# A change to a kernel

A Trainium2 kernel in Tile. Each change is traced through the code before it is run; then its result is given, and at the end why.

## The inputs

From the reference program:

~~~python
D_MODEL = 1024
BATCH = 1
SEQ = 256
DEPTH = 2
D_MIX = D_MODEL
S5_WIDTH = D_MIX // 4
S5_GROUP = 16
S5_NGROUPS = S5_WIDTH // S5_GROUP
S5_STATE = 64
SSD_WIDTH = (3 * D_MIX) // 8
SSD_HEADDIM = 64
SSD_HEADS = SSD_WIDTH // SSD_HEADDIM
SSD_NGROUPS = 2
SSD_STATE = 128
SSD_CHUNK = 128
GDN_WIDTH = D_MIX - S5_WIDTH - SSD_WIDTH
GDN_HEADDIM = 64
GDN_HEADS = GDN_WIDTH // GDN_HEADDIM
GDN_CHUNK = 64
CONV_K = 4
D_FF = 3584
N_EXPERTS = 8
TOP_K = 2
N_DENSE = (DEPTH + 1) // 2
N_MOE = DEPTH // 2
EPS = 1e-6
SSD_CONV_DIM = SSD_WIDTH + 2 * SSD_NGROUPS * SSD_STATE
GDN_CONV_DIM = 3 * GDN_WIDTH
IN_SIZES = (S5_WIDTH, SSD_WIDTH, SSD_CONV_DIM, SSD_HEADS, GDN_CONV_DIM, GDN_WIDTH, GDN_HEADS, GDN_HEADS)
D_IN_PROJ = sum(IN_SIZES)
IN_SPLITS = tuple(sum(IN_SIZES[:i + 1]) for i in range(len(IN_SIZES) - 1))
kernel_name = "hymba_s5_ssd_gdn_moe_trunk"
_first_inputs = setup_inputs
_narrow_inputs = setup_inputs
~~~

The reference program's inputs, by name, type and shape:

~~~text
x: float32 [1, 256, 1024]
norm_mix: float32 [2, 1024]
w_in: float32 [2, 1024, 3090]
w_out: float32 [2, 1024, 1024]
s5_a_re: float32 [2, 16, 64]
s5_a_im: float32 [2, 16, 64]
s5_b_re: float32 [2, 16, 64, 16]
s5_b_im: float32 [2, 16, 64, 16]
s5_c_re: float32 [2, 16, 16, 64]
s5_c_im: float32 [2, 16, 16, 64]
s5_d: float32 [2, 16, 16]
s5_log_step: float32 [2, 16]
s5_w_glu: float32 [2, 256, 256]
s5_norm: float32 [2, 256]
ssd_conv_w: float32 [2, 4, 896]
ssd_conv_b: float32 [2, 896]
ssd_dt_bias: float32 [2, 6]
ssd_a_log: float32 [2, 6]
ssd_d: float32 [2, 6]
ssd_norm: float32 [2, 384]
gdn_conv_w: float32 [2, 4, 1152]
gdn_a_log: float32 [2, 6]
gdn_dt_bias: float32 [2, 6]
gdn_norm: float32 [2, 64]
norm_ffn: float32 [2, 1024]
ff_w_gate: float32 [1, 1024, 3584]
ff_w_up: float32 [1, 1024, 3584]
ff_w_down: float32 [1, 3584, 1024]
moe_router: float32 [1, 1024, 8]
moe_w_gate: float32 [1, 8, 1024, 3584]
moe_w_up: float32 [1, 8, 1024, 3584]
moe_w_down: float32 [1, 8, 3584, 1024]
norm_final: float32 [1024]
~~~

## The kernel

This version passes the check below. Parts that the changes do not touch are left out, as marked.

~~~python
import math
from contextlib import ExitStack, contextmanager
import concourse.bass as bass
import concourse.tile as tile
from concourse import mybir
from concourse._compat import with_exitstack
F32 = mybir.dt.float32
F32R = mybir.dt.float32r
BF = mybir.dt.bfloat16
I32 = mybir.dt.int32
U8 = mybir.dt.uint8
AF = mybir.ActivationFunctionType
OP = mybir.AluOpType
AX = mybir.AxisListType
EPS = 1e-6
D = 1024
S = 256
# ... lines 18 to 35 left out
def tile_hymba_trunk(ctx: ExitStack, tc: tile.TileContext, p: dict, out: bass.AP):
    nc = tc.nc
    const = ctx.enter_context(tc.tile_pool(name="const", bufs=1))
# ... lines 39 to 41 left out
    cur = {}
    class act:
        @staticmethod
        def tile(shape, dt, **kw):
            return cur['p'].tile(shape, dt, **kw)
# ... lines 47 to 54 left out
    def using(pool):
        old = cur['p']
        cur['p'] = pool
        yield
        cur['p'] = old
    @contextmanager
    def stage_pool(name, words, bufs, side="left"):
# ... lines 62 to 68 left out
    V, A, G, T = nc.vector, nc.scalar, nc.gpsimd, nc.tensor
    def ps(tag, name, shape=(128, 512), dt=F32):
        return psum.tile(list(shape), dt, tag=tag, name=name, bufs={"P": 2, "S": 2, "G": 4}[tag])
    col_i = act.tile([128, 128], I32, name="col_i")
    G.iota(col_i, pattern=[[1, 128]], base=0, channel_multiplier=0)
    row_i = act.tile([128, 128], I32, name="row_i")
    G.iota(row_i, pattern=[[0, 128]], base=0, channel_multiplier=1)
    ident = const.tile([128, 128], F32, name="ident")
    V.tensor_tensor(out=ident, in0=col_i, in1=row_i, op=OP.is_equal)
# ... lines 78 to 81 left out
    V.tensor_tensor(out=up_inc, in0=col_i, in1=row_i, op=OP.is_ge)
    lo_str = const.tile([128, 128], F32, name="lo_str")
    V.tensor_tensor(out=lo_str, in0=col_i, in1=row_i, op=OP.is_lt)
    neg_bf = const.tile([128, 128], BF, name="neg_bf")
    V.tensor_scalar(out=neg_bf, in0=lo_str, scalar1=-1e30, scalar2=None, op0=OP.mult)
    iota_f = const.tile([128, 128], F32, name="iota_f")
    V.tensor_scalar(out=iota_f, in0=col_i, scalar1=1, scalar2=None, op0=OP.add)
# ... lines 89 to 95 left out
    V.tensor_tensor(out=xr_i, in0=col_i, in1=row_i, op=OP.bitwise_xor)
    up_str = act.tile([128, 128], I32, name="up_str")
    V.tensor_tensor(out=up_str, in0=col_i, in1=row_i, op=OP.is_gt)
# ... lines 99 to 103 left out
        V.tensor_scalar(out=t_i, in0=xr_i, scalar1=lv, scalar2=None, op0=OP.logical_shift_right)
        V.tensor_scalar(out=t_i, in0=t_i, scalar1=1, scalar2=None, op0=OP.is_equal)
        V.tensor_tensor(out=m, in0=t_i, in1=up_str, op=OP.mult)
        lmask[b] = m
    X = const.tile([128, 2, D], F32, name="X")
# ... lines 109 to 146 left out
        V.tensor_scalar(out=half2, in0=par2[:, :72], scalar1=0.5, scalar2=None, op0=OP.mult)
        columns(rows1, par1[:, 32:114], 82)
        V.tensor_scalar(out=half1[:, 32:112], in0=par1[:, 32:112], scalar1=0.5, scalar2=None, op0=OP.mult)
        V.tensor_scalar(out=half1[:, 112:114], in0=par1[:, 112:114], scalar1=4.0, scalar2=None, op0=OP.mult)
        V.tensor_tensor(out=wr, in0=wr, in1=bc(par1[:, 24:32], NE), op=OP.mult)
# ... lines 152 to 158 left out
    def load(src, k, n, more=None, parts=1):
        slot = cur['ring'][cur['pos'] % len(cur['ring'])]
# ... lines 161 to 172 left out
    def stage(src, on=V):
# ... lines 174 to 182 left out
        A.activation(out=h, in_=src, func=AF.Copy)
        on.tensor_tensor(out=l, in0=src, in1=h.bitcast(F32), op=OP.subtract)
# ... lines 185 to 187 left out
        T.matmul(o, lhsT=lh, rhs=rh, start=start, stop=False)
        T.matmul(o, lhsT=lh, rhs=rl, start=False, stop=False)
        T.matmul(o, lhsT=ll, rhs=rh, start=False, stop=stop)
# ... lines 191 to 193 left out
        V.tensor_scalar(out=y.bitcast(I32), in0=a.bitcast(I32), scalar1=-0.5, scalar2=float(0x5f3759df),
                        op0=OP.mult, op1=OP.add)
        for _ in range(3):
# ... lines 197 to 200 left out
    def exact_exp(o, x, t, q):
        MG = 12582912.0
        V.tensor_scalar(out=t, in0=x, scalar1=1.0 / math.log(2.0), scalar2=MG, op0=OP.mult, op1=OP.add)
        V.tensor_scalar(out=t, in0=t, scalar1=-MG, scalar2=-126.0, op0=OP.add, op1=OP.max)
        V.tensor_scalar(out=t, in0=t, scalar1=127.0, scalar2=None, op0=OP.min)
        c1 = 0.693359375
        V.scalar_tensor_tensor(out=q, in0=t, scalar=-c1, in1=x, op0=OP.mult, op1=OP.add)
        V.scalar_tensor_tensor(out=q, in0=t, scalar=c1 - math.log(2.0), in1=q, op0=OP.mult, op1=OP.add)
        V.tensor_scalar(out=q, in0=q, scalar1=-0.36, scalar2=0.36, op0=OP.max, op1=OP.min)
        V.tensor_scalar(out=o, in0=q, scalar1=1.0 / 40320, scalar2=None, op0=OP.mult)
        for c in (5040, 720, 120, 24, 6, 2, 1):
            V.scalar_tensor_tensor(out=o, in0=o, scalar=1.0 / c, in1=q, op0=OP.add, op1=OP.mult)
        V.tensor_scalar(out=t.bitcast(I32), in0=t, scalar1=127.0, scalar2=2.0 ** 23, op0=OP.add, op1=OP.mult)
        V.scalar_tensor_tensor(out=o, in0=o, scalar=1.0, in1=t, op0=OP.add, op1=OP.mult)
# ... lines 215 to 217 left out
            j = act.tile([128, 512], F32, name="sqj", bufs=1)
            A.activation(out=j, in_=X[:, n, f * 512:f * 512 + 512], func=AF.Square, accum_out=ss[:, f:f + 1])
        a = act.tile([128, 1], F32, name=f"ms{n}")
        V.tensor_tensor(out=a, in0=ss[:, 0:1], in1=ss[:, 1:2], op=OP.add)
        V.tensor_scalar(out=a, in0=a, scalar1=1.0 / D, scalar2=EPS, op0=OP.mult, op1=OP.add)
# ... lines 223 to 227 left out
                j = act.tile([128, 512], F32, name="sqj", bufs=1)
                A.activation(out=j, in_=X[:, n, f * 512:f * 512 + 512], func=AF.Square, accum_out=ss[:, n, f:f + 1])
        a = (pool or act).tile([128, 2], F32, name="msr")
        V.tensor_tensor(out=a, in0=ss[:, :, 0], in1=ss[:, :, 1], op=OP.add)
        V.tensor_scalar(out=a, in0=a, scalar1=1.0 / D, scalar2=EPS, op0=OP.mult, op1=OP.add)
        return a, rsqrt(a, [128, 2], "xr", pool)
    def along(r, pool):
        pb = ps("G", "prb")
# ... lines 236 to 238 left out
        A.activation(out=rB, in_=pb[:, 0:S], func=AF.Copy)
# ... lines 240 to 251 left out
                pt = ps("G", "pthT")
# ... lines 253 to 276 left out
    def s5_small():
# ... lines 278 to 281 left out
        are, aim = par3[:, 0:16], par3[:, 16:32]
# ... lines 283 to 288 left out
        V.tensor_tensor(out=ang, in0=aim, in1=stp, op=OP.mult)
        MG = 12582912.0
        V.tensor_scalar(out=tmp, in0=ang, scalar1=1.0 / (2 * math.pi), scalar2=MG, op0=OP.mult, op1=OP.add)
        V.tensor_scalar(out=tmp, in0=tmp, scalar1=-MG, scalar2=None, op0=OP.add)
        c1 = 6.28125
        c2 = 0.0019350051879882812
# ... lines 295 to 298 left out
        V.tensor_scalar(out=ang, in0=ang, scalar1=PI_, scalar2=-PI_, op0=OP.min, op1=OP.max)
        V.scalar_tensor_tensor(out=tmp2, in0=ang, scalar=-1.0, in1=ang, op0=OP.mult, op1=OP.max)
        V.tensor_scalar(out=tmp2, in0=tmp2, scalar1=-1.0, scalar2=math.pi / 2, op0=OP.mult, op1=OP.add)
        A.activation(out=sn, in_=ang, func=AF.Sin)
        A.activation(out=cs, in_=tmp2, func=AF.Sin)
        ex = t16("ex")
        V.tensor_tensor(out=ex, in0=are, in1=stp, op=OP.mult)
        exact_exp(mag, ex, t16("ext"), t16("exq"))
        V.tensor_tensor(out=s5m4, in0=mag, in1=mag, op=OP.mult)
        V.tensor_tensor(out=s5m4, in0=s5m4, in1=s5m4, op=OP.mult)
        V.memset(s5pre[:, 0, :], 1.0)
        V.memset(s5pim[:, 0, :], 0.0)
        V.tensor_tensor(out=s5pre[:, 1, :], in0=mag, in1=cs, op=OP.mult)
        V.tensor_tensor(out=s5pim[:, 1, :], in0=mag, in1=sn, op=OP.mult)
        V.tensor_tensor(out=den, in0=are, in1=are, op=OP.mult)
        V.tensor_tensor(out=tmp, in0=aim, in1=aim, op=OP.mult)
        V.tensor_tensor(out=den, in0=den, in1=tmp, op=OP.add)
        V.reciprocal(out=den, in_=den)
        fre, fim = s5f[:, 0, :], s5f[:, 1, :]
        V.scalar_tensor_tensor(out=fre, in0=s5pre[:, 1, :], scalar=-1.0, in1=are, op0=OP.add, op1=OP.mult)
        V.tensor_tensor(out=tmp, in0=s5pim[:, 1, :], in1=aim, op=OP.mult)
        V.tensor_tensor(out=fre, in0=fre, in1=tmp, op=OP.add)
        V.tensor_tensor(out=fre, in0=fre, in1=den, op=OP.mult)
# ... lines 322 to 340 left out
        prev = (cs, sn)
        for k in range(1, 8):
# ... lines 343 to 350 left out
            prev = (c, s)
    def s5_prep(l, keep, ET, EB, EC, tag="S"):
# ... lines 353 to 364 left out
        rs = keep.tile([128, 8, 64], F32, name="rs")
# ... lines 366 to 419 left out
        for q in range(2):
            for g in range(2):
                r_ = slice(64 * g, 64 * g + 64)
                A.activation(out=cm[r_, q, :, 1:5, 16 * g:16 * g + 16], in_=cd[r_, q], func=AF.Copy)
                A.activation(out=cm[r_, q, :, 0, 16 * g:16 * g + 16], in_=cT[r_, q], func=AF.Copy,
                             scale=1.0 if q == 0 else -1.0)
# ... lines 426 to 445 left out
    def conv(src, rB, wcols, bias, dst, half=True):
# ... lines 447 to 449 left out
        acc = act.tile([128, S], F32, name="cacc", tag="cacc", bufs=2)
# ... lines 451 to 474 left out
    def proj_tok(src, hT, n_cols, tag, more=None):
        pts = [ps(tag, f"ptok{n}") for n in range(2)]
        for k4 in range(2):
            raw = load(src[512 * k4:512 * k4 + 512, :], 4, n_cols,
                       None if more is None else more[512 * k4:512 * k4 + 512, :])
            for k2 in range(2):
                w3 = stage(raw[:, 2 * k2:2 * k2 + 2, :])
                for n in range(2):
                    for kk in range(2):
                        k = 4 * k4 + 2 * k2 + kk
                        mm3(pts[n][:, :n_cols], tuple(h[:, k, n * 128:n * 128 + 128] for h in hT),
                            tuple(w[:, kk, :] for w in w3), k == 0, k == 7)
        return pts
    @contextmanager
    def s5scope(l):
# ... lines 490 to 492 left out
        with scope(f"s5w{l}", "right") as keep:
            with scope("s5p", "right"):
                *_, w = s5_prep(l, keep, *[{'G': G, 'V': V}[x] for x in S5E])
# ... lines 496 to 503 left out
    def layer_mix(l, pm):
# ... lines 505 to 538 left out
        mark('gate', l)
# ... lines 540 to 542 left out
        for n in range(2):
# ... lines 544 to 546 left out
            A.activation(out=beta[:, n, :], in_=ptz[n][:, 384:390], func=AF.Tanh, scale=rhal[n])
            thz = act.tile([128, 384], F32, name="thz", tag="tz", bufs=1)
            A.activation(out=thz, in_=ptz[n][:, 0:384], func=AF.Tanh, scale=rhal[n])
# ... lines 550 to 554 left out
        for q in range(5):
            wdth = 256 if q < 4 else 128
            raw = load(win[:, C_QKV + 256 * q:C_QKV + 256 * q + wdth], 8, wdth)
            pp = ps("G", "pqkv")
            proj_ch(raw, hT, pp)
            for c in range(wdth // 128):
                ch = 2 * q + c
                conv(pp[:, c * 256:c * 256 + 256], rB, gcols(ch), None, qkv_dst[ch], not SIL[l])
# ... lines 563 to 569 left out
        A.activation(out=e_, in_=e_, func=AF.Exp, scale=-1.0)
# ... lines 571 to 623 left out
        with scope("late", "right"):
# ... lines 625 to 744 left out
            def gdn_out(n):
# ... lines 746 to 751 left out
                V.tensor_reduce(out=mo, in_=tq, axis=AX.X, op=OP.add)
# ... lines 753 to 763 left out
                A.activation(out=mh, in_=v3, func=AF.Identity, scale=half1[:, 112 + l:113 + l])
# ... lines 765 to 810 left out
            with using(pm):
# ... lines 812 to 819 left out
                for c0, wdth, ch0 in ((C_B, 256, 3), (C_C, 256, 5), (C_XS, 256, 0), (C_XS + 256, 128, 2)):
                    raw = load(win[:, c0:c0 + wdth], 8, wdth)
                    pp = ps("P", "pxbc")
                    proj_ch(raw, hT, pp)
                    for c in range(wdth // 128):
                        ch = ch0 + c
                        conv(pp[:, c * 256:c * 256 + 256], rB, scols(ch), half1[:, 88 + l * 7 + ch:89 + l * 7 + ch], dst[ch])
# ... lines 827 to 829 left out
                for n in range(2):
                    tz = act.tile([128, 384], F32, name="tz", tag="tz", bufs=1)
                    A.activation(out=tz, in_=ptz[n][:, 0:384], func=AF.Tanh, scale=rhal[n])
                    V.scalar_tensor_tensor(out=zs_[:, n, :], in0=tz, scalar=1.0, in1=ptz[n][:, 0:384], op0=OP.add, op1=OP.mult)
            with using(pm):
                hscope.__exit__(None, None, None)
            mark('s5p', l)
            with s5scope(l) as s5w:
                mark('s5c', l)
                with scope("s5x", "right") if l == 0 else using(x5):
                    UV = act.tile([128, 8, 64], F32, name="UV", tag="UV")
                    puv = ps("S", "puv")
                    for b in range(4):
                        for i in range(4):
                            T.matmul(puv.rearrange("p (c i j) -> p c i j", c=2, i=4)[32 * b:32 * b + 32, :, i, :],
                                     lhsT=ident[:, 32 * i:32 * i + 32], rhs=UC[:, :, b, :], start=True, stop=True,
                                     tile_position=(0, 32 * b))
# ... lines 847 to 851 left out
                    rc, rs_ = (s5w[x].rearrange("p t j -> p (t j)") for x in ('rc', 'rs'))
# ... lines 853 to 889 left out
                    A.activation(out=y2, in_=y2, func=AF.Tanh, scale=math.sqrt(2.0 / math.pi))
# ... lines 891 to 894 left out
                    for i in range(4):
                        for b in range(4):
                            T.matmul(pyc.rearrange("p (c b j) -> p c b j", c=2, b=4)[32 * i:32 * i + 32, :, b, :],
                                     lhsT=ident[:, 32 * b:32 * b + 32], rhs=g2[:, i::4, :], start=True, stop=True,
                                     tile_position=(0, 32 * i))
# ... lines 900 to 907 left out
                    A.activation(out=tg, in_=pgl, func=AF.Tanh, scale=0.25)
# ... lines 909 to 940 left out
            with scope("ssd"):
                xdt = [act.tile([128, 6, 64], F32, name=f"xdt{n}") for n in range(2)]
                xD = [act.tile([128, 6, 64], F32, name=f"xD{n}") for n in range(2)]
                for n in range(2):
                    px = ps("P", "px")
                    for j in range(3):
                        T.transpose(px[:, j * 128:j * 128 + 128], xT[:, j, n * 128:n * 128 + 128], ident)
                    px3 = px[:, 0:384].rearrange("p (h d) -> p h d", h=6)
# ... lines 949 to 986 left out
                ms = act.tile([128, 4], F32, name="ms")
                for n in range(2):
# ... lines 989 to 1002 left out
                    V.tensor_reduce(out=ms[:, 2 * n:2 * n + 2], in_=tq.rearrange("p (g h) d -> p g (h d)", g=2), axis=AX.X, op=OP.add)
                if raw_x:
                    ge = act.tile([128, 2], F32, name="ge")
                    V.tensor_scalar(out=ge, in0=xa, scalar1=4 * EPS, scalar2=None, op0=OP.mult)
                    V.scalar_tensor_tensor(out=ms.rearrange("p (n g) -> p n g", n=2), in0=ms.rearrange("p (n g) -> p n g", n=2),
                                           scalar=1.0 / 192, in1=bc(ge, 2), op0=OP.mult, op1=OP.add)
                else:
                    V.tensor_scalar(out=ms, in0=ms, scalar1=1.0 / 192, scalar2=4 * EPS, op0=OP.mult, op1=OP.add)
                fs = rsqrt(ms, [128, 4], "fs")
                for n in range(2):
# ... lines 1013 to 1017 left out
                    for j in range(3):
# ... lines 1019 to 1021 left out
                        A.activation(out=mh, in_=src, func=AF.Identity, scale=wc)
# ... lines 1023 to 1029 left out
        accs = [[ps("SP"[n], f"acc{n}{f}") for f in range(2)] for n in range(2)]
        staged = {}
        seq = tuple(range(8))
        raw = {}
        for i, k in enumerate(seq):
            if k not in raw:
                two = k + 1 < 8 and i + 1 < 8 and seq[i + 1] == k + 1
                r = load(wo[128 * k:128 * k + (256 if two else 128), :], 2 if two else 1, 1024)
                for j in range(1 + two):
                    raw[k + j] = r[:, j:j + 1, :]
            staged[k] = stage(raw[k])
            if i < 5:
                order = [(k, n, f) for n in range(2) for f in range(2)]
            elif i == 7:
                order = [(kk, n, f) for n in range(2) for f in range(2) for kk in seq[5:]] if FF[0] else \
                    [(kk, n, f) for n in range(2) for kk in seq[5:] for f in range(2)]
            else:
                continue
            for kk, n, f in order:
                mx = (m5h[:, kk], m5l[:, kk]) if kk < 2 else [(mixs if kk < 5 else mixg)[:, q, (kk - 2) % 3] for q in range(2)]
                mm3(accs[n][f], tuple(m[:, n * 128:n * 128 + 128] for m in mx),
                    tuple(w[:, 0, f * 512:f * 512 + 512] for w in staged[kk]), kk == seq[0], kk == seq[7])
        mark('xadd', l)
        for n in range(2):
            for f in range(2):
                xs = X[:, n, f * 512:f * 512 + 512]
                V.tensor_tensor(out=xs, in0=xs, in1=accs[n][f], op=OP.add)
        mark(None, l)
    def ffn_dense(hT, pt, beside):
        wg, wu, wd = p['ff_w_gate'][0], p['ff_w_up'][0], p['ff_w_down'][0]
        accs = [[ps("PS"[n], f"acc{n}{f}") for f in range(2)] for n in range(2)]
        for m in range(7):
            gh = act.tile([128, 4, S], F32R, name="gh", bufs=2)
            glo = act.tile([128, 4, S], F32R, name="glo", bufs=2)
            for hf in range(2):
                pg, pu = ps("G", "pfg"), ps("G", "pfu")
                pgu = [(pp, load(w[:, m * 512 + hf * 256:m * 512 + hf * 256 + 256], 8, 256)) for pp, w in ((pg, wg), (pu, wu))]
                if FF[2] and m + hf == 0:
                    w3s = [stage(w, on=on) for (_, w), on in zip(pgu, ({0: (V, V), 1: (V, G), 2: (G, G), 3: (G, V)}[FF[3]]))]
                    for q, c, kh in ((0, 0, 0), (1, 0, 0), (0, 0, 1), (0, 1, 0), (0, 1, 1), (1, 0, 1), (1, 1, 0), (1, 1, 1)):
                        for k in range(4 * kh, 4 * kh + 4):
                            mm3(pgu[q][0][:, 256 * c:256 * c + 256], tuple(w[:, k, c * 128:c * 128 + 128] for w in w3s[q]),
                                tuple(h[:, k, :] for h in hT), k == 0, k == 7)
                else:
                    for pp, w in pgu:
                        proj_ch(w, hT, pp)
                if m + hf == 0:
                    with tc.high_priority(offset=FF[5]):
                        with using(pt):
                            _, r = rows_rstd()
# ... lines 1080 to 1085 left out
                hh = gh[:, hf * 2:hf * 2 + 2, :].rearrange("p c s -> p (c s)")
                hl = glo[:, hf * 2:hf * 2 + 2, :].rearrange("p c s -> p (c s)")
# ... lines 1088 to 1092 left out
            for c2 in range(2):
                w3.append(stage(load(wd[m * 512 + c2 * 256:m * 512 + c2 * 256 + 256, :], 2, 1024)))
                if m < 6:
                    order = [(c2 * 2 + cc, n, f) for cc in range(2) for n in range(2) for f in range(2)]
                elif FF[1]:
                    order = [(c, n, f) for n in range(2) for f in range(2) for c in range(4)] if c2 else ()
                else:
                    order = [(c, n, f) for n in range(2) for c in range(4) for f in range(2)] if c2 else ()
# ... lines 1101 to 1104 left out
        for n in range(2):
            for f in range(2):
                xs = X[:, n, f * 512:f * 512 + 512]
                V.scalar_tensor_tensor(out=xs, in0=accs[n][f], scalar=r[:, n:n + 1], in1=xs, op0=OP.mult, op1=OP.add)
    def route(cw, rk, cnt, r):
        caps = act.tile([1, 8], F32, name="caps")
        G.memset(caps, 64.0)
        for e in range(NE):
            if len(GROUPS[e]) > 1:
                G.memset(caps[:, e:e + 1], float(sum(n for _, n in GROUPS[e])))
# ... lines 1115 to 1117 left out
        for n in range(2):
            xT = act.tile([128, 2, 4, 128], F32, name="xT", bufs=2)
            for k4 in range(2):
                pt = ps("G", "ptxT")
                for kk in range(4):
                    k = k4 * 4 + kk
                    T.transpose(pt[:, kk * 128:kk * 128 + 128], X[:, n, k * 128:k * 128 + 128], ident)
                o = xT[:, k4].rearrange("p k s -> p (k s)")
                if k4:
# ... lines 1127 to 1131 left out
        with ExitStack() as st:
            if MO:
                st.enter_context(tc.issue_after(la.ins)), st.enter_context(tc.issue_after(lv.ins))
            _, rr = rows_rstd()
# ... lines 1136 to 1148 left out
        V.tensor_reduce(out=ng, in_=gt, axis=AX.X, op=OP.add)
# ... lines 1150 to 1160 left out
        def rest():
# ... lines 1162 to 1167 left out
            V.tensor_reduce(out=cnt[:, 8:9], in_=over, axis=AX.X, op=OP.max)
# ... lines 1169 to 1175 left out
            V.tensor_reduce(out=den, in_=cw, axis=AX.X, op=OP.add)
            V.reciprocal(out=den, in_=den)
            V.tensor_tensor(out=den, in0=den, in1=r, op=OP.mult)
            V.tensor_tensor(out=cw, in0=cw, in1=bc(den, 8), op=OP.mult)
        return rest
    FEW = 32
# ... lines 1182 to 1191 stand in the diff
        c_ = sum(PLACE[k_][1] for k_ in PLACE)
        for e_, f_ in batch_:
            PLACE[e_, f_] = (sum(v_[1] for v_ in PLACE.values()), dict(GROUPS[e_])[f_])
        BOUNDS.append((c_, sum(v_[1] for v_ in PLACE.values())))
    NCOL = BOUNDS[-1][1]
# ... lines 1197 to 1208 stand in the diff
            slot = cur['ring'][cur['pos'] % len(cur['ring'])]
            cur['pos'] += 1
            v = slot[:, :2048].rearrange("p (k n) -> p k n", k=2)
            src = wd[e][256 * i:256 * i + 256, :].rearrange("(p k) n -> p k n", k=2)
            if e == STEPS[-1][0] and i > 11:
                for k in range(2):
                    nc.sync.dma_start(v[:, k], src[:, k])
# ... lines 1216 to 1231 stand in the diff
        cw = act.tile([128, 2, 8], F32, name="cw")
        rk = act.tile([128, 2, 8], F32, name="rkk")
        cnt = act.tile([1, 10], I32, name="cnt")
        r = act.tile([128, 2], F32, name="r")
        RS = {k: i for i, k in enumerate(PLACE)}
        rsl = act.tile([128, len(RS) + 1], F32, name="rsl")
        G.memset(rsl, 1.0)
        cws = rsl[:, len(RS):]
        xs = act.tile([128, 8, NCOL - 128], F32, name="xs")
        xw = act.tile([128, 8, 256], F32R, name="xw")
        def one_hot(dst, n, e, first, on=G):
            io = iota_f[:, :n].unsqueeze(1).to_broadcast([128, dst.shape[2] // n, n])
            for i in range(2):
# ... lines 1245 to 1252 stand in the diff
            for n in range(2):
                T.transpose(pt[:, n * 128:n * 128 + 128], oh[:, n, :], ident)
            A.activation(out=ot.rearrange("p n s -> p (n s)"), in_=pt, func=AF.Copy)
            return ot
        def rows(e, first=0):
            o, n = PLACE[e, first]
            if n == 128:
# ... lines 1260 to 1268 stand in the diff
            def step(k):
# ... lines 1270 to 1278 stand in the diff
                    A.activation(out=hi, in_=px[:, :128], func=AF.Identity, scale=w)
                    V.scalar_tensor_tensor(out=lo, in0=px[:, :128], scalar=w, in1=hi.bitcast(F32), op0=OP.mult, op1=OP.subtract)
                    c += 128
                o = c - 128 * (c > PLACE[7, 0][0])
                A.activation(out=xs[:, k, o:o + c1 - c], in_=px[:, c - c0:], func=AF.Identity, scale=w)
            return [lambda k=k: step(k) for k in range(8)]
        def slot_scale(o, oh, r=r.unsqueeze(2)):
            m, k = o.shape[0], oh.shape[2]
            pr = ps("G", "prs", (128, 1))[:m]
            for i in range(0, m, k):
                for n in range(2):
# ... lines 1290 to 1302 stand in the diff
                one_hot(od, PLACE[e, first][1], e, first)
# ... lines 1304 to 1335 stand in the diff
                            T.matmul(pgu[q], lhsT=xw[:, k, xo:xo + 128], rhs=part[:, kk],
                                     start=k == 0 and xo == 0 and part is h, stop=k == 7 and part is l)
            def split_down(acc, h2, w, c2, m):
                for cc in range(2):
                    c = c2 * 2 + cc
                    h, l = (x[:, 0] for x in staged(w[:, cc:cc + 1]))
                    for part, q in ((h, 0), (h, 1), (l, 0)):
                        for f in range(2):
                            T.matmul(acc[f], lhsT=h2[:, q, c * 128:c * 128 + 128], rhs=part[:, f * 512:f * 512 + 512],
                                     start=m + c + q == 0 and part is h, stop=m == 6 and c == 3 and part is l)
            def turn_split(sg):
                pt = ps("G", "pmt")
                for c in range(4):
                    T.transpose(pt[:, c * 128:c * 128 + 128], of_block(sg, c), ident)
                h = act.tile([128, 2, 512], F32R, name="ht", tag="y", bufs=3)
# ... lines 1351 to 1365 stand in the diff
                A.activation(out=sg, in_=pgu[0], func=AF.Silu, scale=rs)
                V.tensor_tensor(out=sg, in0=sg, in1=pgu[1], op=OP.mult)
                return sg
# ... lines 1369 to 1375 left out
            def gated(pt, n, tag):
                v = pt[:, 0:8 * n].rearrange("p (c q s) -> p c q s", c=4, q=2)
                h = act.tile([128, 4, n], F32, name="hs", tag=tag)
                A.activation(out=h, in_=v[:, :, 0], func=AF.Silu)
                V.tensor_tensor(out=h, in0=h, in1=v[:, :, 1], op=OP.mult)
                return h
            def turn_half(g, tag):
                pt = ps("G", "pmts")
# ... lines 1384 to 1399 stand in the diff
                    for f in range(2):
                        T.matmul(acc[f], lhsT=h[:, c], rhs=w[:, cc, f * 512:f * 512 + 512], start=m == 0 and c == 0, stop=m == 6 and c == 3)
            def half_down(acc, h, w, c2, m):
                for cc in range(2):
                    c = c2 * 2 + cc
                    for f in range(2):
                        T.matmul(acc[64 * f:64 * f + 64], lhsT=h[:, c, :], rhs=w[:, cc, f * 512:f * 512 + 512],
                                 start=m == 0 and c == 0, stop=m == 6 and c == 3, tile_position=(0, 64 * f), skip_group_check=True)
            def few_down(acc, h, w, c2, m):
                for j in range(4):
                    f, cc = j // 2, j % 2
                    T.matmul(acc[32 * j:32 * j + 32], lhsT=h[:, c2 * 2 + cc, :], rhs=w[:, cc, f * 512:f * 512 + 512],
                             start=m + c2 == 0, stop=m == 6 and c2 == 1, tile_position=(0, 32 * j), skip_group_check=True)
            def put(e, pz, n, f):
                xs = X[:, n, f * 512:f * 512 + 512]
                V.scalar_tensor_tensor(out=xs, in0=pz, scalar=cw[:, n, e:e + 1], in1=xs, op0=OP.mult, op1=OP.add)
            def split(acc, by=None):
                y = act.tile([128, 2, 512], F32R, name="y", tag="y", bufs=3)
                if by is None:
                    A.activation(out=y[:, 0], in_=acc, func=AF.Copy)
                    V.tensor_tensor(out=y[:, 1], in0=acc, in1=y[:, 0].bitcast(F32), op=OP.subtract)
                else:
                    A.activation(out=y[:, 0], in_=acc, func=AF.Identity, scale=by)
                    V.scalar_tensor_tensor(out=y[:, 1], in0=acc, scalar=by, in1=y[:, 0].bitcast(F32), op0=OP.mult, op1=OP.subtract)
                return y
            def final(src, wF):
# ... lines 1426 to 1432 stand in the diff
                V.tensor_scalar(out=a, in0=a, scalar1=1.0 / D, scalar2=EPS, op0=OP.mult, op1=OP.add)
                q = rsqrt(a, [128, 2], "xr")
                for n in range(2):
                    o = act.tile([128, D], F32, name="of", tag="y", bufs=3)
# ... lines 1437 to 1440 left out
            pzs, ots = {}, {}
# ... lines 1442 to 1449 left out
            def put_back(e, wide, halves):
                hy = [(split(a), ot) for a, ot in halves]
                def half(f, yw):
                    for n in range(2):
                        pz = ps("G", "psc")
                        of = [(wide[1][:, n, :], yw[:, q]) for q in range(2)] if wide else []
                        of += [x for y, ot in hy for x in parts_of(y, ot, n, f)]
                        for j, (o, y) in enumerate(of):
                            T.matmul(pz, lhsT=o, rhs=y, start=j == 0, stop=j == len(of) - 1)
# ... lines 1459 to 1463 left out
            def put_wide(e, acc, ot):
                for f in range(2):
                    y = split(acc[f])
                    for n in range(2):
                        pz = ps("G", "psc")
                        for q in range(2):
                            T.matmul(pz, lhsT=ot[:, n, :], rhs=y[:, q], start=q == 0, stop=q == 1)
# ... lines 1471 to 1500 stand in the diff
                                for f in range(2):
# ... lines 1502 to 1545 stand in the diff
                        pzs[n, f] = ps("G", "psc")
                        T.matmul(pzs[n, f], lhsT=ident, rhs=X[:, n, f * 512:f * 512 + 512], start=True, stop=False)
                down(*prev)
# ... lines 1549 to 1555 stand in the diff
                    if m < 7:
                        pp = [[ps("G", "pmg") for q in range(2)] for t in range(nt)]
                        for k2 in range(4):
                            w = take()
                            for t in range(nt):
                                wide_up(pp[t], tiles[t][0], w, k2)
                        sgs = [gate(pp[t], tiles[t][2], f'gs{t}') for t in range(nt)]
                    if m > 0:
                        for c2 in range(2):
                            w = take()
                            for t in range(nt):
                                wide_down(acc[t], hts[t], w, c2, m - 1)
                    if m < 7:
                        hts = [turn(sg) for sg in sgs]
                for t in range(nt):
                    put_wide(e, acc[t], tiles[t][1])
            def general(x0, xt):
                V.tensor_copy(x0, X)
                for e in range(NE):
                    first = more(e, 128, xt[0], x0, 0)
                    n_tok = nc.values_load(cnt[0:1, e:e + 1], min_val=0, max_val=S)
                    with tc.If(n_tok > 128) as c:
                        expert(e, [first, more(e, 128, xt[1], x0)])
                    with c.Else():
                        expert(e, [first])
                final(lambda n, f: X[:, n, f * 512:f * 512 + 512], norm_weight())
            over = nc.values_load(cnt[0:1, 8:9], min_val=0, max_val=S)
            at = cur['pos']
# ... lines 1584 to 1587 left out
            with c.Else():
                cur['ring'], cur['pos'] = ring, at
# ... lines 1590 to 1593 left out
    for l in range(2):
        with scope(f"mix{l}") as pm:
            layer_mix(l, pm)
        if l == 0:
# ... lines 1598 to 1600 left out
            with stage_pool("stgf", 2048, 2, "right"), scope("ffn") as pm, scope("ffnT", "right") as pt:
# ... lines 1602 to 1604 left out
                with scope("s5p", "right") as p5:
                    cur['p'] = pm
                    prep = s5_prep(1, kp, G, G, G, "G")
                    def step():
                        with using(p5):
# ... lines 1610 to 1643 left out
~~~

## The check

Each version is built for the chip and then run in the instruction-level simulator with its race detector on. The run must end, and the outputs must be finite and agree with the reference within bounds. A version can fail by a data race, a semaphore race, a deadlock, NaN or inf, wrong values, a read of memory that it has not written, or a refusal by the build. The simulator fills memory that was never written with NaN and refuses most reads of bytes that still belong to an earlier tile. Tile gives a tile its slot at its first write; tiles of one tag take their slots in the order in which the code first writes them, while other ready work may be reordered; a deadlock over slots is found when the kernel is built.

## Change 1, to the kernel above

~~~diff
--- before.py
+++ after.py
@@ -1182,10 +1182,12 @@
     GROUPS = {e: [(0, 64)] for e in (2, 3, 4, 5, 6)}
     GROUPS.update({e: [(0, 64), (64, FEW)] for e in (0, 1)})
     GROUPS[7] = [(0, 128), (128, FEW)]
-    BESIDE = [(e, m) for e in (3, 4, 5) for m in range(7)]
-    STEPS = [(2, 0), (2, 1), (2, 2), (0, 0), (0, 1), (2, 3), (0, 2), (0, 3), (2, 4), (0, 4), (2, 5), (0, 5), (2, 6), (0, 6)]
-    STEPS += [x for m in range(7) for x in BESIDE[3 * m:3 * m + 1] + [(7, m)] + BESIDE[3 * m + 1:3 * m + 3]]
-    STEPS += [(1, 0), (6, 0), (1, 1), (6, 1), (1, 2), (1, 3), (6, 2), (1, 4), (6, 3), (1, 5), (6, 4), (1, 6), (6, 5), (6, 6)]
+    TWO = [(0, 1), (2, 3), (4, 5), (6,)]
+    BESIDE = [(e, ms) for e in (3, 4, 5) for ms in TWO]
+    STEPS = [(e, ms) for ms in TWO for e in (2, 0)]
+    for i_, x_ in enumerate(BESIDE):
+        STEPS += [x_] + [(7, (m_,)) for m_, at_ in enumerate((0, 1, 2, 4, 5, 6, 8)) if at_ == i_]
+    STEPS += [(e, ms) for ms in TWO for e in (1, 6)]
     BATCHES = [[(2, 0)], [(7, 0), (7, 128), (0, 0), (0, 64)], [(3, 0), (4, 0), (5, 0), (6, 0), (1, 0), (1, 64)]]
     PLACE, BOUNDS = {}, []
     for batch_ in BATCHES:
@@ -1197,12 +1199,13 @@
     def moe(ring):
         wg, wu, wd = p['moe_w_gate'][0], p['moe_w_up'][0], p['moe_w_down'][0]
         cur['ring'], cur['pos'] = ring, 0
-        def load_up(e, m, k2):
+        def load_up(e, ms, j):
             slot = cur['ring'][cur['pos'] % len(cur['ring'])]
             cur['pos'] += 1
-            v = slot[:, :2048].rearrange("p (k n) -> p k n", k=4)
+            two = len(ms)
+            v = slot[:, :2048].rearrange("p (q k n) -> p q k n", q=2, n=512 * two)
             for q, w in enumerate((wg, wu)):
-                nc.sync.dma_start(v[:, 2 * q:2 * q + 2], w[e][256 * k2:256 * k2 + 256, m * 512:m * 512 + 512]
+                nc.sync.dma_start(v[:, q], w[e][256 // two * j:256 // two * (j + 1), ms[0] * 512:ms[0] * 512 + 512 * two]
                                   .rearrange("(k p) n -> p k n", p=128))
             return v
         def load_down(e, i):
@@ -1216,16 +1219,13 @@
             else:
                 nc.sync.dma_start(v, src)
             return v
-        def ups(e, m):
-            return [lambda k2=k2: load_up(e, m, k2) for k2 in range(4)]
-        def downs(e, m):
-            return [lambda i=i: load_down(e, i) for i in (2 * m, 2 * m + 1)]
         def w_loads(steps):
-            out, prev = [], None
-            for x in steps:
-                out += ups(*x) + (downs(*prev) if prev else [])
-                prev = x
-            return out + downs(*prev)
+            out, prev = [], []
+            for e, ms in list(steps) + [(0, ())]:
+                out += [lambda e=e, ms=ms, j=j: load_up(e, ms, j) for j in range(4 * len(ms))]
+                out += prev
+                prev = [lambda e=e, i=i: load_down(e, i) for m in ms for i in (2 * m, 2 * m + 1)]
+            return out
         def of_block(g, c):
             return g[:, 256 * (c // 2) + c % 2:256 * (c // 2) + 256:2]
         wcol = par1[:, 24:32]
@@ -1245,8 +1245,9 @@
                 on.tensor_scalar(out=dst[:, i].rearrange("p (r n) -> p r n", n=n), in0=io, scalar1=rk[:, i, e:e + 1],
                                 scalar2=-float(first), op0=OP.subtract, op1=OP.is_equal)
         def gather(px, k, oh, src):
-            for n in range(2):
-                T.matmul(px, lhsT=src[:, n, k * 128:k * 128 + 128], rhs=oh[:, n, :], start=n == 0, stop=n == 1)
+            for i, x in enumerate(src):
+                for n in range(2):
+                    T.matmul(px, lhsT=x[:, n, k * 128:k * 128 + 128], rhs=oh[:, n, :], start=i + n == 0, stop=i + n == len(src))
         def turned(oh, **kw):
             ot = act.tile([128, 2, 128], F32R, name="ohT", **kw)
             pt = ps("G", "ptoh", (128, 256))
@@ -1260,9 +1261,11 @@
                 return xw
             o -= 128 * (o > PLACE[7, 0][0])
             return xs[:, :, o:o + n]
-        def take_in(b, on=G, **kw):
+        def take_in(b, on=G, parts=None, **kw):
             c0, c1 = BOUNDS[b]
-            oh = act.tile([128, 2, c1 - c0], F32, name="oh", **kw)
+            oh = act.tile([128, 2, c1 - c0], F32R if parts else F32, name="oh", **kw)
+            src = [X]
+            oh32 = oh.bitcast(F32) if parts else oh
             for e, first in BATCHES[b]:
                 o, n = PLACE[e, first]
                 one_hot(oh[:, :, o - c0:o - c0 + n], n, e, first, on)
@@ -1270,9 +1273,11 @@
                 if k == 7:
                     for e, first in BATCHES[b]:
                         o, n = PLACE[e, first]
-                        slot_scale(rsl[:max(64, n), RS[e, first]:RS[e, first] + 1], oh[:, :, o - c0:o - c0 + n])
+                        slot_scale(rsl[:max(64, n), RS[e, first]:RS[e, first] + 1], oh32[:, :, o - c0:o - c0 + n])
                 px = ps("G", "pxe")[:, :c1 - c0]
-                gather(px, k, oh, X)
+                if parts and k % 4 == 0:
+                    src[:] = parts(k)
+                gather(px, k % 4 if parts else k, oh, src)
                 c, w = c0, wcol[:, k:k + 1]
                 if BATCHES[b][0] == (7, 0):
                     hi, lo = xw[:, k, :128], xw[:, k, 128:]
@@ -1290,13 +1295,15 @@
                     T.matmul(pr[i:i + k], lhsT=oh[:, n], rhs=r[:, n], start=n == 0, stop=n == 1,
                              **(dict(tile_position=(0, i), skip_group_check=True) if k < m else {}))
             A.activation(out=o, in_=pr, func=AF.Copy)
+        pmoe = cur['p']
+        def with_moe(f):
+            with using(pmoe):
+                return f()
         with scope("nrm"):
             ready = [f() for f in w_loads(STEPS)[:len(ring)]]
             rest = route(cw, rk, cnt, r)
-            todo = take_in(0, V)
+            first = with_moe(lambda: take_in(0, V))
             rest()
-            for f in todo:
-                f()
         with scope("experts"):
             def back(e, first=0):
                 od = act.tile([128, 2, 128], F32, name="od", tag="t2_c", bufs=2)
@@ -1304,32 +1311,35 @@
                 def rest():
                     if e == STEPS[-1][0]:
                         slot_scale(cws, od, cw[:, :, e:e + 1])
-                    ots[e, first] = turned(od, tag="ohT", bufs=5)
+                    ots[e, first] = turned(od, tag="ohT", bufs=4)
                 return rest
             def more(e, n, x, x0, first=128):
                 oh = act.tile([128, 2, 128], F32, name="ohm", tag="t2_c", bufs=2)
                 one_hot(oh, n, e, first)
                 for k in range(8):
                     px = ps("G", "pxm", (128, n))
-                    gather(px, k, oh[:, :, :n], x0)
+                    gather(px, k, oh[:, :, :n], [x0])
                     A.activation(out=x[:, k], in_=px, func=AF.Identity, scale=wcol[:, k:k + 1])
                 rs = act.tile([128, 1], F32, name="rs", tag="rs", bufs=2)
                 slot_scale(rs, oh)
-                return x, turned(oh, tag="ohT", bufs=5), rs
+                return x, turned(oh, tag="ohT", bufs=4), rs
             def wide_up(pgu, x, w, k2):
                 for q in range(2):
                     for kk in range(2):
                         k = 2 * k2 + kk
-                        T.matmul(pgu[q], lhsT=x[:, k], rhs=w[:, 2 * q + kk, :], start=k == 0, stop=k == 7)
+                        T.matmul(pgu[q], lhsT=x[:, k], rhs=w[:, q, kk], start=k == 0, stop=k == 7)
             def staged(src):
                 h, l = (act.tile([128, 1024], F32R, name=t, tag=t, bufs=3).rearrange("p (k n) -> p k n", k=src.shape[1])
                         for t in ("his", "los"))
                 A.activation(out=h, in_=src, func=AF.Copy)
                 V.tensor_tensor(out=l, in0=src, in1=h.bitcast(F32), op=OP.subtract)
                 return h, l
+            def split_x(k):
+                h, l = staged(X[:, :, 128 * k:128 * k + 512])
+                return [h, l]
             def split_up(pgu, w, k2):
                 for q in range(2):
-                    h, l = staged(w[:, 2 * q:2 * q + 2])
+                    h, l = staged(w[:, q])
                     for part, xo in ((h, 0), (h, 128), (l, 0)):
                         for kk in range(2):
                             k = 2 * k2 + kk
@@ -1351,15 +1361,13 @@
                 A.activation(out=h[:, 0], in_=pt, func=AF.Copy)
                 V.tensor_tensor(out=h[:, 1], in0=pt, in1=h[:, 0].bitcast(F32), op=OP.subtract)
                 return h
-            def half_up(pp, x, w, k2):
-                for kk in range(2):
-                    k = 2 * k2 + kk
-                    for q in range(2):
-                        T.matmul(pp[64 * q:64 * q + 64], lhsT=x[:, k, :], rhs=w[:, 2 * q + kk, :], start=k == 0, stop=k == 7,
-                                 tile_position=(0, 64 * q), skip_group_check=True)
+            def half_up(pp, x, w, k):
+                for q in range(2):
+                    T.matmul(pp[64 * q:64 * q + 64], lhsT=x[:, k, :], rhs=w[q], start=k == 0, stop=k == 7,
+                             tile_position=(0, 64 * q), skip_group_check=True)
             def few_up(pp, x, w, k2):
                 for j in range(4):
-                    T.matmul(pp[32 * j:32 * j + 32], lhsT=x[:, 2 * k2 + j % 2, :], rhs=w[:, j, :], start=k2 == 0, stop=k2 == 3,
+                    T.matmul(pp[32 * j:32 * j + 32], lhsT=x[:, 2 * k2 + j % 2, :], rhs=w[j % 2][j // 2], start=k2 == 0, stop=k2 == 3,
                              tile_position=(0, 32 * j), skip_group_check=True)
             def gate(pgu, rs, tag):
                 sg = act.tile([128, 512], F32, name="sg", tag=tag)
@@ -1384,16 +1392,16 @@
                 for c in range(4):
                     T.transpose(pt[:, c * 128:c * 128 + 128], of_block(g, c), ident)
                 return gated(pt, 64, tag)
-            def turn_few(g):
+            def turn_few(g, tag):
                 pt = ps("G", "pmtf")
                 for c in range(4):
                     T.transpose(pt[:, c * 128:c * 128 + 128], of_block(g, c), ident)
                 v = pt.rearrange("p (c q j s) -> p (c q) j s", c=4, q=2, j=2)
-                t = act.tile([128, 8 * FEW], F32, name="tf", tag="tf")
+                t = act.tile([128, 8 * FEW], F32, name="tf", tag="t2_c", bufs=2)
                 V.tensor_copy(t.rearrange("p (c s) -> p c s", s=FEW), v[:, :, 0])
                 V.tensor_tensor(out=t.rearrange("p (c s) -> p c s", s=FEW), in0=t.rearrange("p (c s) -> p c s", s=FEW),
                                 in1=v[:, :, 1], op=OP.add)
-                return gated(t, FEW, "hf")
+                return gated(t, FEW, tag)
             def wide_down(acc, h, w, c2, m):
                 for cc in range(2):
                     c = c2 * 2 + cc
@@ -1426,7 +1434,7 @@
                 ss = act.tile([128, 2, 2], F32, name="ssf")
                 for n in range(2):
                     for f in range(2):
-                        j = act.tile([128, 512], F32, name="sqj", tag="gsf")
+                        j = act.tile([128, 512], F32, name="sqj", tag="gf0")
                         A.activation(out=j, in_=src(n, f), func=AF.Square, accum_out=ss[:, n, f:f + 1])
                 a = ss[:, :, 0]
                 V.tensor_tensor(out=a, in0=a, in1=ss[:, :, 1], op=OP.add)
@@ -1471,30 +1479,30 @@
                         put(e, pz, n, f)
             def stream(ready):
                 acc, prev, late, turns = {}, None, [], {}
-                two, one = (take_in(b, tag="y", bufs=3) for b in (1, 2))
-                todo = [lambda i=i: [f() for f in two[i:i + 2]] for i in range(0, 8, 2)] + one
+                for f in first:
+                    f()
+                todo = [take_in(b, parts=split_x, tag="y", bufs=3) for b in (1, 2)]
+                todo = [todo[0]] + [todo[1][i:i + 3] for i in (0, 3, 6)]
                 loads = w_loads(STEPS)[len(ready):]
                 ready = list(ready)
                 def take():
                     return ready.pop(0) if ready else loads.pop(0)()
-                def gap():
-                    if todo:
-                        todo.pop(0)()
-                def down(e, m, hs):
+                def down(e, ms, hs):
                     split_ = GROUPS[e][0][1] == 128
-                    if m == 0:
+                    if ms[0] == 0:
                         acc[e] = [ps("P", "macc")] if len(GROUPS[e]) > 1 else [ps("S", "macc")]
                         if split_:
                             acc[e] = [acc[e] + [ps("P", "macc")]]
                         if len(GROUPS[e]) > 1:
                             acc[e].append(ps("PS"[split_], "maccf"))
-                    w = [take(), take()]
-                    for c2 in range(2):
-                        (split_down if split_ else half_down)(acc[e][0], hs[0], w[c2], c2, m)
-                    if len(hs) > 1:
+                    for m, h in zip(ms, hs):
+                        w = [take(), take()]
                         for c2 in range(2):
-                            few_down(acc[e][1], hs[1], w[c2], c2, m)
-                    if (e, m) == STEPS[-1]:
+                            (split_down if split_ else half_down)(acc[e][0], h[0], w[c2], c2, m)
+                        if len(h) > 1:
+                            for c2 in range(2):
+                                few_down(acc[e][1], h[1], w[c2], c2, m)
+                    if (e, ms) == STEPS[-1]:
                         y = split(acc[e][0], cws)
                         for n in range(2):
                             for q in range(2):
@@ -1502,44 +1510,71 @@
                                     o, v = parts_of(y, ots[e, 0], n, f)[q]
                                     T.matmul(pzs[n, f], lhsT=o, rhs=v, start=False, stop=q == 1)
                         final(lambda n, f: pzs[n, f], cur['wF'])
-                    elif m == 6:
+                    elif ms[-1] == 6:
                         assert not todo
-                        of = [(a, ots[e, first]) for a, (first, _) in zip(acc[e], GROUPS[e])]
+                        of = [(a, ots[e, f]) for a, (f, _) in zip(acc[e], GROUPS[e])]
                         late.extend(put_back(e, of[0], of[1:]) if split_ else put_back(e, None, of))
-                for e, m in STEPS:
+                def up(e, ms):
                     split_, few = GROUPS[e][0][1] == 128, len(GROUPS[e]) > 1
-                    rs = [rsl[:, RS[e, first]:RS[e, first] + 1] for first, _ in GROUPS[e]]
-                    pgu = [ps("G", "pmg") for _ in range(1 + split_)]
-                    pgf = ps("G", "pmf") if few else None
+                    rs = [rsl[:, RS[e, f]:RS[e, f] + 1] for f, _ in GROUPS[e]]
+                    pgu = [ps("G", "pmg") for _ in range(1 + split_) for _ in ms]
+                    pgf = [ps("G", "pmf") for _ in ms] if few else None
                     for k4 in range(2):
-                        w = [take(), take()]
-                        for k2 in range(2):
+                        for k2 in (2 * k4, 2 * k4 + 1):
+                            if len(ms) == 2:
+                                w2 = [take(), take()]
+                                w = [[[v[:, q, 0, 512 * i:512 * i + 512] for q in range(2)] for v in w2] for i in range(2)]
+                            else:
+                                v = take()
+                                w = [[[v[:, q, kk] for q in range(2)] for kk in range(2)]]
+                            wf = w if len(ms) == 2 else wf + w if k2 % 2 else w
                             if split_:
-                                split_up(pgu, w[k2], 2 * k4 + k2)
+                                split_up(pgu, v, k2)
                             else:
-                                half_up(pgu[0], rows(e, 0), w[k2], 2 * k4 + k2)
+                                for kk in range(2):
+                                    for i in range(len(ms)):
+                                        half_up(pgu[i], rows(e, 0), w[i][kk], 2 * k2 + kk)
+                            if few and (len(ms) == 2 or k2 % 2):
+                                for i, x in enumerate(wf):
+                                    if len(ms) == 2:
+                                        few_up(pgf[i], rows(e, GROUPS[e][1][0]), x, k2)
+                                    else:
+                                        few_up(pgf[0], rows(e, GROUPS[e][1][0]), x, k2 - 1 + i)
+                    out = []
+                    for i in range(len(ms)):
+                        if split_:
+                            g = gate(pgu, rs[0], "gs0")
+                        else:
+                            g = act.tile([128, 512], F32, name="gs", tag=f"gs{i}")
+                            A.activation(out=g, in_=pgu[i], func=AF.Identity, scale=rs[0])
+                        gf = None
                         if few:
-                            for k2 in range(2):
-                                few_up(pgf, rows(e, GROUPS[e][1][0]), w[k2], 2 * k4 + k2)
-                        if late:
-                            late.pop(0)()
-                    if split_:
-                        g = gate(pgu, rs[0], "gs0")
-                    else:
-                        g = act.tile([128, 512], F32, name="gs", tag="gs0")
-                        A.activation(out=g, in_=pgu[0], func=AF.Identity, scale=rs[0])
-                    if few:
-                        gf = act.tile([128, 512], F32, name="gs", tag="gsf")
-                        V.tensor_scalar(out=gf, in0=pgf, scalar1=rs[1], scalar2=None, op0=OP.mult)
-                    gap()
+                            gf = act.tile([128, 512], F32, name="gs", tag=f"gf{i}")
+                            V.tensor_scalar(out=gf, in0=pgf[i], scalar1=rs[1], scalar2=None, op0=OP.mult)
+                        out.append((g, gf))
+                    return out
+                for e, ms in STEPS:
+                    gs = up(e, ms)
                     if prev:
+                        n_late = len(late)
                         down(*prev)
-                    gap()
+                        for f in late[:n_late]:
+                            f()
+                        del late[:n_late]
+                    if todo:
+                        for f in todo.pop(0):
+                            f()
                     if e in turns:
                         turns.pop(e)()
-                    if 2 <= m < 2 + len(GROUPS[e]):
-                        turns[e] = back(e, GROUPS[e][m - 2][0])
-                    prev = (e, m, [turn_split(g) if split_ else turn_half(g, "hs0")] + ([turn_few(gf)] if few else []))
+                    at = ms[0] // (1 if e == 7 else 2) - 1
+                    if 0 <= at < len(GROUPS[e]):
+                        turns[e] = back(e, GROUPS[e][at][0])
+                    hs = []
+                    for i, (g, gf) in enumerate(gs):
+                        hs.append([turn_split(g) if GROUPS[e][0][1] == 128 else turn_half(g, f"hs{i}")])
+                        if gf is not None:
+                            hs[-1].append(turn_few(gf, f"hf{i}"))
+                    prev = (e, ms, hs)
                 cur['wF'] = norm_weight()
                 for n in range(2):
                     for f in range(2):
@@ -1549,7 +1584,7 @@
             def expert(e, tiles):
                 nt = len(tiles)
                 acc = [[ps("PS"[t], f"macc{t}{f}") for f in range(2)] for t in range(nt)]
-                rest = w_loads([(e, m) for m in range(7)])
+                rest = w_loads([(e, (m,)) for m in range(7)])
                 def take():
                     return rest.pop(0)()
                 for m in range(8):
~~~

### Trace

**Step 1. The hunks.**
- STEPS: items become (expert, tuple of blocks). TWO pairs the blocks, and BESIDE and the final interleave change.
- load_up: one ring slot holds 2048 words as (q k n), n = 512 or 1024. w_loads is rewritten for tuples.
- gather takes a list of sources. take_in gains `parts`, an F32R `oh` and the view `oh32`.
- Batch 0's `oh` moves to pool `pmoe`, and its steps run inside stream.
- ohT goes from 5 buffers to 4. wide_up, split_up, half_up and few_up get new weight indices. split_x is new.
- turn_few's `t` moves to tag t2_c, bufs 2. hf, hs, gs and gf get indexed tags. final's `sqj` uses gf0.
- stream: todo, down, up and the draining of `late` are rewritten.
- expert calls w_loads with one-block tuples.

**Step 2. Weight loads.** For ms=(0,1), two=2 and `256 // two * j` gives rows 128j to 128j+127, columns 0 to 1023. The slot view has n=1024, k=1, so q=0 fills words 0 to 1023 and q=1 fills 1024 to 2047. There are 8 loads, j=0..7. up takes two per k2, eight in all. For ms=(6,), two=1 gives 256 rows, k=2, n=512 and four loads, one take per k2. Does the order match? w_loads emits the ups of a step, then the previous step's downs, and stream calls up, then down(*prev). The sentinel `(0, ())` adds no ups and flushes the last downs. In expert the order is four ups, then two downs of m-1, as its loop takes them. It agrees.

**Step 3. Matmul indices.** half_up at pair k2=3: w2[1] is load 7, rows 896..1023, and k = 2*3+1 = 7, the stop. few_up used `w[:, j, :]` with j = 2q+kk; now it uses `w[j % 2][j // 2]`, that is [kk][q], with x index 2*k2 + j%2. These are the same operands. With one block, wf holds k2 even plus k2 odd, and few_up gets k2-1 and k2. For expert 7, `split_up(pgu, v, k2)` sees v[:, q] of shape [128,2,512]. All consistent.

**Step 4. gather.** With [X]: start at i+n=0, stop at 1. With [h, l]: sums 0,1,1,2, start once, stop once at 2. split_x(0) covers columns 0..511 and split_x(4) covers 512..1023, and k%4 selects within them. `oh` is F32R against F32R h and l, and slot_scale reads it through the F32 view. Widths are 64, then 128+32+64+32=256, then 5*64+32=352, each within one bank's 512 words. The values 0 and 1 are exact, and h+l carries X.

**Step 5. Are gathered rows ready?** Step 0 is (2,(0,1)), and `first` ran before it. Its trip pops all of batch 1. Trips 1, 2 and 3 pop batch 2's steps 0-2, 3-5 and 6-7. Trip 1 is expert 0, whose rows and rsl are written. Experts 3 and 7 start at trips 8 and 9. Does split_x's pair survive between chunks? The other users of his/los are expert 7's split_up and split_down, from trip 9 on, so three slots suffice. The `oh` tiles hold at most two of the three y slots until trip 3, and no y is needed in that time. Puts into X come after trip 7, so the gathers read the original X.

**Step 6. Does t2_c deadlock?** Trip 2 makes od A (expert 2), trip 3 makes od B (expert 0), and then turn_few wants a third slot, twice. A is freed by `turns.pop(2)()` in trip 4. Its transpose needs a G bank. Two pmtf are held and up(2,(4,5)) takes two pmg, so four are in use. The pmg are emptied into gs0 and gs1, whose readers in trip 3 (turn_half) are not blocked. ptoh then gets a bank without needing the blocked down(0,(2,3)). Ready work may be ordered past the blocked work, so A frees and the t tiles follow in turn.

Expert 7's m=1 after (3,(2,3)) is the same shape with one pmtf. Trip (1,(4,5)), with the ods of 6 and of (1,64) live, waits on (6,(4,5)), a non-few step needing two banks. No cycle is found.

**Step 7. ohT with four.** Experts 2 and 0 hold three and finish by trip 9. Expert 7 holds two, and beside it there is one of 3, 4 or 5 with its successor. Expert 4's is made at (4,(4,5)), after 3's late work. The last stretch has two for expert 1 and one for expert 6, after 5's put back. Four covers it.

**Step 8. Space.** gs1 already existed through `f'gs{t}'`, and tf and one ohT slot are dropped. gf1, hs1, hf1 and the 512-byte `oh` may be added. The total cannot be formed from the printed lines.

**Step 9. Is every entry of `late` run?** The only drain is now:
`n_late = len(late)`, `down(*prev)`, `for f in late[:n_late]: f()`, `del late[:n_late]`.
Entries are appended by `late.extend(put_back(...))` inside down when ms[-1]==6, so they run one trip later.

First case: down(2,(6,)) runs in trip 7 (0,(6,)), when late was empty. Its entries run in trip 8, which is correct. Middle case: down(7,(6,)) runs in the trip of (5,(2,3)), and its entries run in (5,(4,5)), which is correct.

Last case: STEPS ends (1,(4,5)), (6,(4,5)), (1,(6,)), (6,(6,)). In trip (1,(6,)), prev is (6,(4,5)) and nothing is appended. In trip (6,(6,)), prev is (1,(6,)) and n_late=0. down appends expert 1's put-back callables, and `late[:0]` runs none. The loop ends.

**Step 10. Does anything after the loop drain it?** The lines there are `cur['wF'] = norm_weight()`, the n and f loops with `pzs[n, f] = ps("G", "psc")` and the ident matmul, then `down(*prev)`. After that `def expert` begins. prev is (6,(6,)), which takes the `(e, ms) == STEPS[-1]` branch: it adds only expert 6's y and calls final. No line pops late. In the old order (1,6),(6,5),(6,6), down(1,6) ran in trip (6,5), and the two `late.pop(0)()` in trip (6,6) drained it. That slack is gone.

**Step 11. What is lost.** half(f) in put_back scatters the expert's result through psc. Its return lines are left out, but what it returns is called as callables, so work is deferred to them. Expert 1's weighted output for its tokens (groups 0 and 64) does not reach X before `T.matmul(pzs[n, f], lhsT=ident, rhs=X...)`. All memory is written and finite. The general branch is unaffected, but inputs within the capacities go through stream.

**Step 12. Weighing.** The slot pressure of step 6 could stop the build only if the order were rigid, and the space sum is open. The lost put back of expert 1 is certain on every schedule of the stream path. The forecast is finite outputs that miss expert 1's share and differ from the reference.

Verdict before the run: it gives wrong values (chance of passing: 4 in 100).

### Result

The version deadlocked.

~~~text
DeadlockException: Deadlock detected!
Tile tf_16489 (needed by I-16490, InstTensorCopy from kernel.py::1401) is waiting for a slot of tag 't2_c' of pool 'experts' (bufs=2); all of that tag's slots are held by od_16304, od_16473.
If the tiles on a line above must be live at the same time, raise bufs= for their tag or give some of them another tag.
  line 1675, in kernel: with _tile.TileContext(nc, schedule_with_timeline_sim=True) as tc:
~~~

## Trying a fix

The message puts `tf_16489` behind tag `t2_c`, whose two slots are held by `od_16304` and `od_16473`. By the instruction count, these are expert 2's `od` from trip 2 and expert 0's from trip 3. The first `turn_few` of trip 3 asks next, but the `od` tiles are read only by `turns.pop(e)()` in trips 4 and 5. The change set this off by moving `t` into `t2_c`; step 6 relied on later work running first. `t` needs a slot whose release lies before its write. `gf{i}` supplies one: its transposes end just before `t`, and its 512 words hold the 256. Reviving tag `tf` would cost space. Separately, steps 9 to 11 hold: expert 1's entries stay in `late`, so they are drained before X is read.

~~~diff
--- before.py
+++ after.py
@@ -1393,14 +1393,14 @@
                     T.transpose(pt[:, c * 128:c * 128 + 128], of_block(g, c), ident)
                 return gated(pt, 64, tag)
-            def turn_few(g, tag):
+            def turn_few(g, i):
                 pt = ps("G", "pmtf")
                 for c in range(4):
                     T.transpose(pt[:, c * 128:c * 128 + 128], of_block(g, c), ident)
                 v = pt.rearrange("p (c q j s) -> p (c q) j s", c=4, q=2, j=2)
-                t = act.tile([128, 8 * FEW], F32, name="tf", tag="t2_c", bufs=2)
+                t = act.tile([128, 8 * FEW], F32, name="tf", tag=f"gf{i}")
                 V.tensor_copy(t.rearrange("p (c s) -> p c s", s=FEW), v[:, :, 0])
                 V.tensor_tensor(out=t.rearrange("p (c s) -> p c s", s=FEW), in0=t.rearrange("p (c s) -> p c s", s=FEW),
                                 in1=v[:, :, 1], op=OP.add)
-                return gated(t, FEW, tag)
+                return gated(t, FEW, f"hf{i}")
             def wide_down(acc, h, w, c2, m):
                 for cc in range(2):
@@ -1574,6 +1574,8 @@
                         hs.append([turn_split(g) if GROUPS[e][0][1] == 128 else turn_half(g, f"hs{i}")])
                         if gf is not None:
-                            hs[-1].append(turn_few(gf, f"hf{i}"))
+                            hs[-1].append(turn_few(gf, i))
                     prev = (e, ms, hs)
+                for f in late:
+                    f()
                 cur['wF'] = norm_weight()
                 for n in range(2):
~~~

In `gf{i}` each holder is finished before the next one is written: the transposes free `gf`, and `gated` frees `t` with an `hf{i}` slot that an earlier `down` has released. `t2_c` then holds only `od` tiles, at most two at a time. No tag grows. The added drain restores expert 1's share before the ident matmuls. The open risks are the space total and a fault in left-out lines that the deadlock hid. Chance of passing: 84 in 100.

The patched version passed the check.

The run confirms that the two hunks together build and agree with the reference; neither was tested alone, and the patched version was not run on a chip. The patch cures the fault for the check. It gives up sharing `t2_c`. Where the pool's default, which stands in left-out lines, is one slot, the next `gf{i}` now waits until `gated` has read `t`. One correction: `t2_c` does not hold "only `od` tiles", since `more` writes `name="ohm", tag="t2_c"` in the general branch.

## Why change 1 failed

The rule is the check's: a tile takes its slot at its first write, in code order within its tag, and a deadlock over slots stops the build. Before the change the separate tag `tf` protected `turn_few`. Why the later freeing transpose could not be scheduled first is not shown by the printed lines. The second fault has its own rule: a deferred list must be drained after its last append and before X is read. The old order of `STEPS` left one more trip for that.

On a chip. The build stops while the instructions are being ordered, so no program exists and nothing reaches a chip.

The trace in hindsight. Step 6 found the exact demand, "turn_few wants a third slot", then closed it with "Ready work may be ordered past the blocked work, so A frees". That the reordering would reach into the next step was assumed. The same assumption carried its "No cycle is found" for expert 7's m=1 and for trip (1,(4,5)), where two `od` tiles are also live when `turn_few` asks. Three claims on `bufs=2`, with the release one step later and a blocked `down(*prev)` written before it, should have weighed as the leading risk. Step 12 put the build stop below the numeric fault, though a build stop comes first of all. Its sentence that the slot pressure "could stop the build only if the order were rigid" took it for granted that the order was not, and the build stopped.

Steps 9 to 11 read a second fault in the code: expert 1's entries are never called. That they carry its whole share rests in part on the left-out end of `put_back`. The failing version never ran, so its wrong values were not seen. The patched version drains `late` after the loop, and its pass does not show what that hunk does alone.

To carry over. When a temporary is moved onto a tag whose other tiles are live until a use written later, such as a deferred callable in a later step, count the live tiles at the temporary's first write. If they fill `bufs`, do not rely on the scheduler to pull the later release forward.
